# Residual and output tail: where the adaLN gate is applied to the convolution half, with the x2 loads, scratch buffer and semaphores that go with it

A Trainium2 kernel in raw Bass, reviewed for correctness before it was run.

## The reference

~~~python
import jax, jax.numpy as jnp
from jax import lax
import numpy as np
D_MODEL = 1024
BATCH = 1
SEQ = 512
DEPTH = 1
D_MIX = D_MODEL
D_ATTN = D_MIX // 2
D_CONV = D_MIX - D_ATTN
N_HEADS = 8
HEAD_DIM = D_ATTN // N_HEADS
CONV_WIDTH = 3
MOBA_BLOCK = 256
MOBA_TOPK = 3
Q_CHUNK = 64
ROPE_THETA = 10000.0
EPS = 1e-6
NEG = -1e30
kernel_name = "hymba_moba_shortconv_adaln_block"
def rmsnorm(x, g):
    xf = x.astype(jnp.float32)
    y = xf * lax.rsqrt(jnp.mean(xf * xf, axis=-1, keepdims=True) + EPS)
    return (y * g.astype(jnp.float32)).astype(x.dtype)
def rope(t, positions):
    half = HEAD_DIM // 2
    inv_freq = ROPE_THETA ** (-jnp.arange(half, dtype=jnp.float32) / half)
    ang = positions.astype(jnp.float32)[..., None] * inv_freq
    cos = jnp.cos(ang)[:, :, None, :]
    sin = jnp.sin(ang)[:, :, None, :]
    t1 = t[..., :half].astype(jnp.float32)
    t2 = t[..., half:].astype(jnp.float32)
    out = jnp.concatenate([t1 * cos - t2 * sin, t2 * cos + t1 * sin], axis=-1)
    return out.astype(t.dtype)
def moba_attention(q, k, v):
    B, H, S, Dh = q.shape
    nb = -(-S // MOBA_BLOCK)
    s_pad = nb * MOBA_BLOCK
    pad = [(0, 0), (0, 0), (0, s_pad - S), (0, 0)]
    q = jnp.pad(q, pad)
    k = jnp.pad(k, pad)
    v = jnp.pad(v, pad)
    kb = k.reshape(B, H, nb, MOBA_BLOCK, Dh)
    vb = v.reshape(B, H, nb, MOBA_BLOCK, Dh)
    scale = Dh ** -0.5
    n_sel = min(MOBA_TOPK, nb - 1)
    k_mean = jnp.mean(kb.astype(jnp.float32), axis=3)
    n_chunks = s_pad // Q_CHUNK
    q_chunks = q.reshape(B, H, n_chunks, Q_CHUNK, Dh).transpose(2, 0, 1, 3, 4)
    b_ix = jnp.arange(B)[:, None, None]
    h_ix = jnp.arange(H)[None, :, None]
    blk_ids = jnp.arange(nb)
    def chunk(args):
        ci, qc = args
        q_pos = ci * Q_CHUNK + jnp.arange(Q_CHUNK)
        own = (ci * Q_CHUNK) // MOBA_BLOCK
        k_own = lax.dynamic_index_in_dim(kb, own, axis=2, keepdims=False)
        v_own = lax.dynamic_index_in_dim(vb, own, axis=2, keepdims=False)
        k_pos = own * MOBA_BLOCK + jnp.arange(MOBA_BLOCK)
        logit_own = jnp.einsum('bhqd,bhld->bhql', qc, k_own,
                               preferred_element_type=jnp.float32) * scale
        logit_own = jnp.where(k_pos[None, :] <= q_pos[:, None], logit_own, NEG)
        if n_sel == 0:
            p_own = jax.nn.softmax(logit_own, axis=-1).astype(v.dtype)
            return jnp.einsum('bhql,bhld->bhqd', p_own, v_own)
        gate = jnp.einsum('bhqd,bhnd->bhqn', qc.astype(jnp.float32), k_mean)
        gate = jnp.where(blk_ids < own, gate, NEG)
        _, sel = lax.top_k(gate, n_sel)
        valid = sel < own
        sel_flat = sel.reshape(B, H, Q_CHUNK * n_sel)
        k_sel = kb[b_ix, h_ix, sel_flat].reshape(B, H, Q_CHUNK, n_sel, MOBA_BLOCK, Dh)
        v_sel = vb[b_ix, h_ix, sel_flat].reshape(B, H, Q_CHUNK, n_sel, MOBA_BLOCK, Dh)
        logit_past = jnp.einsum('bhqd,bhqnld->bhqnl', qc, k_sel,
                                preferred_element_type=jnp.float32) * scale
        logit_past = jnp.where(valid[..., None], logit_past, NEG)
        logit_past = logit_past.reshape(B, H, Q_CHUNK, n_sel * MOBA_BLOCK)
        logits = jnp.concatenate([logit_past, logit_own], axis=-1)
        p = jax.nn.softmax(logits, axis=-1).astype(v.dtype)
        p_past = p[..., :n_sel * MOBA_BLOCK].reshape(B, H, Q_CHUNK, n_sel, MOBA_BLOCK)
        p_own = p[..., n_sel * MOBA_BLOCK:]
        return (jnp.einsum('bhqnl,bhqnld->bhqd', p_past, v_sel)
                + jnp.einsum('bhql,bhld->bhqd', p_own, v_own))
    out = lax.map(chunk, (jnp.arange(n_chunks), q_chunks))
    out = out.transpose(1, 2, 0, 3, 4).reshape(B, H, s_pad, Dh)
    return out[:, :, :S]
def short_gated_conv(b_gate, c_gate, h, w_conv):
    u = c_gate * h
    y = lax.conv_general_dilated(
        u, w_conv[:, None, :], window_strides=(1,), padding=[(CONV_WIDTH - 1, 0)],
        dimension_numbers=('NWC', 'WIO', 'NWC'), feature_group_count=u.shape[-1])
    return b_gate * y
def setup_inputs(seed: int = 0) -> dict:
    key = jax.random.key(seed)
    ks = jax.random.split(key, 13)
    d_in_cols = 4 * D_ATTN + 4 * D_CONV
    x = jax.random.normal(ks[0], (BATCH, SEQ, D_MODEL), jnp.float32)
    c = jax.random.normal(ks[1], (BATCH, D_MODEL), jnp.float32)
    offsets = jax.random.randint(ks[2], (BATCH, 1), 0, 1024, dtype=jnp.int32)
    positions = jnp.arange(SEQ, dtype=jnp.int32)[None, :] + offsets
    w_ada = jax.random.normal(ks[3], (D_MODEL, 3 * D_MODEL), jnp.float32) * (0.5 * D_MODEL ** -0.5)
    b_ada = 0.01 * jax.random.normal(ks[4], (3 * D_MODEL,), jnp.float32)
    g_norm = 1.0 + 0.02 * jax.random.normal(ks[5], (D_MODEL,), jnp.float32)
    w_in = jax.random.normal(ks[6], (D_MODEL, d_in_cols), jnp.float32) * D_MODEL ** -0.5
    w_conv = jax.random.normal(ks[7], (CONV_WIDTH, D_CONV), jnp.float32) * CONV_WIDTH ** -0.5
    g_attn_out = 1.0 + 0.02 * jax.random.normal(ks[8], (D_ATTN,), jnp.float32)
    g_conv_out = 1.0 + 0.02 * jax.random.normal(ks[9], (D_CONV,), jnp.float32)
    w_out = jax.random.normal(ks[10], (D_MIX, D_MODEL), jnp.float32) * D_MIX ** -0.5
    g_final = 1.0 + 0.02 * jax.random.normal(ks[11], (D_MODEL,), jnp.float32)
    return {"x": x, "c": c, "positions": positions, "w_ada": w_ada, "b_ada": b_ada,
            "g_norm": g_norm, "w_in": w_in, "w_conv": w_conv, "g_attn_out": g_attn_out,
            "g_conv_out": g_conv_out, "w_out": w_out, "g_final": g_final}
def reference(x, c, positions, w_ada, b_ada, g_norm, w_in, w_conv, g_attn_out,
              g_conv_out, w_out, g_final):
    B, S, _ = x.shape
    splits = [D_ATTN, 2 * D_ATTN, 3 * D_ATTN, 4 * D_ATTN,
              4 * D_ATTN + D_CONV, 4 * D_ATTN + 2 * D_CONV, 4 * D_ATTN + 3 * D_CONV]
    for _ in range(DEPTH):
        mod = jax.nn.silu(c) @ w_ada + b_ada
        shift, scale, gate = jnp.split(mod, 3, axis=-1)
        h = rmsnorm(x, g_norm) * (1.0 + scale[:, None, :]) + shift[:, None, :]
        proj = h @ w_in
        q, k, v, z_attn, b_g, c_g, h_c, z_conv = jnp.split(proj, splits, axis=-1)
        q = rope(q.reshape(B, S, N_HEADS, HEAD_DIM), positions).transpose(0, 2, 1, 3)
        k = rope(k.reshape(B, S, N_HEADS, HEAD_DIM), positions).transpose(0, 2, 1, 3)
        v = v.reshape(B, S, N_HEADS, HEAD_DIM).transpose(0, 2, 1, 3)
        y_attn = moba_attention(q, k, v).transpose(0, 2, 1, 3).reshape(B, S, D_ATTN)
        y_attn = rmsnorm(y_attn, g_attn_out) * jax.nn.silu(z_attn)
        y_conv = short_gated_conv(b_g, c_g, h_c, w_conv)
        y_conv = rmsnorm(y_conv, g_conv_out) * jax.nn.silu(z_conv)
        y = jnp.concatenate([y_attn, y_conv], axis=-1) @ w_out
        x = x + gate[:, None, :] * y
    return rmsnorm(x, g_final)
_drawn_inputs = setup_inputs
def setup_inputs(seed=0):
    import zlib
    import numpy as np
    out = dict(_drawn_inputs(seed))
    spreads = {}
    factors = {'b_ada': 6.272, 'g_norm': 7.543, 'g_attn_out': 8.0, 'g_conv_out': 8.0, 'g_final': 2.824}
    for name, (base, spread) in spreads.items():
        noise = np.random.default_rng([zlib.crc32(name.encode()), seed]).standard_normal(out[name].shape)
        drawn = base * np.exp(spread * noise) if base else spread * noise
        out[name] = __import__('jax').numpy.asarray(drawn.astype(out[name].dtype))
    for name, factor in factors.items():
        out[name] = (out[name] * factor).astype(out[name].dtype)
    return out
~~~

## The kernel before

This version passed the check below.

Parts that the change does not touch are left out, as marked.

~~~python
import concourse.bass as bass
from concourse import mybir
from contextlib import ExitStack
F32 = mybir.dt.float32
F32R = mybir.dt.float32r
I32 = mybir.dt.int32
ALU = mybir.AluOpType
ACT = mybir.ActivationFunctionType
P = 128
BANK = 512
HD = 64
TAPS = 3
EPS = 1e-6
MASKED = 1e30
PI = 3.141592653589793
TWO_PI_INV = 1.0 / (2.0 * PI)
ROUND = 1.5 * 2.0 ** 23
PI_BELOW = 3.1415925
C_B, C_GN, C_GA, C_GC, C_WC, C_SIGN, C_INVF, N_PRM = 0, 24, 32, 36, 40, 52, 64, 96
UNITS = ["H0", "B0", "Q1", "K1", "ZC0", "ZA0", "C1", "H1", "B1", "ZC1", "Q2", "K2", "ZA1",
         "C2", "H2", "B2", "Q3", "K3", "ZC2", "C3", "H3", "B3", "ZC3", "ZA2", "ZA3"]
U = {name: n for n, name in enumerate(UNITS)}
NU = len(UNITS)
W_CONV0, W_ATTN0, NSLOT = NU, NU + 4, NU + 8
HEAD_W = 896
# ... lines 26 to 34 left out
def build(nc, x, c, pos, prm_d, ada_d, whead_d, wslots_d, gfin_d, out):
    S, D = x.shape
    KT, TT, NP = D // P, S // P, 4
    assert S == BANK and KT == 8 and TT == 4 and D == 2 * BANK
    NADA = KT + 4
    S_AT = {3: 0, 2: 512, 0: 896, 1: 1024}
    T_AT = {0: 0, 1: 512, 3: 896, 2: 1024}
    S_ORDER = [2, 0, 3, 1]
    TRI = 1280
    SB, TB = [2 * BANK, 5 * BANK], 5 * BANK
    V_BANK = [3, 4, 5, 6]
    PIECES = [(0, 0, 512, 5), (0, 512, 1024, 6), (1, 0, 512, 7), (1, 512, 1024, 4), (2, 0, 512, 1),
              (2, 512, 1024, 0), (3, 0, 512, 2), (3, 512, 768, 3), (3, 768, 1024, 5)]
    gate_d = nc.dram_tensor("gate_row", [P, KT], F32, kind="Internal").ap()
    CONV = PIECES[:7] + [(3, 512, 1024, 3)]
    NC = len(CONV)
    with ExitStack() as ctx:
        cursor = [(nc.sbuf_base + 31) // 32 * 32]
        def at(name, offset, shape, dt=F32):
            return nc.alloc_sbuf_tensor_at(name, [P, *shape], dt, offset=offset)
        def room(size):
# ... lines 56 to 63 left out
        def sem(name):
            return ctx.enter_context(nc.semaphore(name))
        base = cursor[0]
        h_hi = sb("h_hi", [KT, S], F32R)
        h_lo = sb("h_lo", [KT, S], F32R)
        wa_hi = at("wa_hi", base, [4, D], F32R)
        wa_lo = at("wa_lo", base + 16384, [4, D], F32R)
        base = room(6 * 8192)
        w_hi = [at(f"w_hi{i}", base + 8192 * i, [D], F32R) for i in range(6)]
        w_lo = [at(f"w_lo{i}", base + 8192 * i + 4096, [D], F32R) for i in range(6)]
        raw = [sb(f"raw{i}", [D]) for i in range(3)]
        base = cursor[0]
        cos_t, sin_t = sb("cos_t", [S]), sb("sin_t", [S])
        m1, m2 = sb("m1", [S]), sb("m2", [S])
        rq, rk = sb("rq", [S]), sb("rk", [S])
        qd = sb("qd", [2, S], F32R)
        x2 = at("x2", base, [TT, D])
        ang, turns = at("ang", base + 4096, [TT, 32]), at("turns", base + 4096 + 512, [TT, 32])
        posf = at("posf", base + 4096 + 1024, [TT])
        sin_k, cos_k = at("sin_k", base + 8192, [TT, P]), at("cos_k", base + 10240, [TT, P])
        qt = sb("qt", [2, S], F32R)
        base = cursor[0]
        kd = sb("kd", [2, S], F32R)
        sum_junk = at("sum_junk", base, [BANK])
        base = cursor[0]
        kt = sb("kt", [2, S], F32R)
        h32 = at("h32", base, [2, S])
        sq_junk = at("sq_junk", base + 2048, [BANK])
        base = cursor[0]
        v2 = sb("v2", [TT, 8, P], F32R)
        xt = at("xt", base, [TT, D])
        ya_hi, ya_lo = at("ya_hi", base, [NP, S], F32R), at("ya_lo", base + 8192, [NP, S], F32R)
        probs = [sb(f"probs{h}", [TRI]) for h in range(2)]
        pt_hi, pt_lo = sb("pt_hi", [TRI], F32R), sb("pt_lo", [TRI], F32R)
        cz, zc, yc = sb("cz", [S]), sb("zc", [S]), sb("yc", [S])
        u = sb("u", [S + TAPS - 1])
        base = cursor[0]
        yc_hi, yc_lo = sb("yc_hi", [NP, S], F32R), sb("yc_lo", [NP, S], F32R)
        yc_raw, ya_raw = sb("yc_raw", [NP, S]), sb("ya_raw", [NP, S])
        ada = [at(f"ada{i}", base + 8192 * i, [2, D]) for i in range(4)]
        base = cursor[0]
        ytmp, za = sb("ytmp", [S]), sb("za", [S])
        crow = at("crow", base, [D])
        sq = sb("sq", [2, S])
        base = cursor[0]
# ... lines 109 to 129 left out
        ps = ctx.enter_context(nc.psum_tensor("ps", [P, 8 * BANK], F32))
        def bank(b, lo=0, hi=BANK, p0=0, p1=P):
            return ps[p0:p1, b * BANK + lo:b * BANK + hi]
        c_in, pos_in, prm_in, gfin_in = sem("c_in"), sem("pos_in"), sem("prm_in"), sem("gfin_in")
# ... lines 134 to 148 left out
        v_hi, v_lo = sem("v_hi"), sem("v_lo")
        rope_m, rope_r, q_split, k_split, qk_lo = (sem("rope_m"), sem("rope_r"), sem("q_split"), sem("k_split"),
                                                   sem("qk_lo"))
        dup_q, dup_k = sem("dup_q"), sem("dup_k")
        scores, row_min, exps, rec_ok, p_norm = sem("scores"), sem("row_min"), sem("exps"), sem("rec_ok"), sem("p_norm")
        p_tr, p_hi, p_lo, pv_out = sem("p_tr"), sem("p_hi"), sem("p_lo"), sem("pv_out")
        y_tmp, y_attn, za_ok, ya_gated = sem("y_tmp"), sem("y_attn"), sem("za_ok"), sem("ya_gated")
        c_copy, u_ok, tap_ok, y_conv = sem("c_copy"), sem("u_ok"), sem("tap_ok"), sem("y_conv")
        zc_ok, yc_gated = sem("zc_ok"), sem("yc_gated")
        READ_BY = {"C": c_copy, "H": u_ok, "B": y_conv, "ZC": zc_ok, "ZA": za_ok}
        sq_ok = [sem("sqc_ok"), sem("sqa_ok")]
        sq_add = [sem("sqc_add"), sem("sqa_add")]
        ssq_out, ssq_ok, rs_ok = sem("ssq_out"), sem("ssq_ok"), sem("rs_ok")
        y_hi, yc_low_ok, ya_low_ok = sem("y_hi"), sem("yc_low_ok"), sem("ya_low_ok")
        gate_out, gate_in, w_gated = sem("gate_out"), sem("gate_in"), sem("w_gated")
        acc_out, x2_ok, x2_sq, x2_g = [sem("acc_conv"), sem("acc_attn")], sem("x2_ok"), sem("x2_sq"), sem("x2_g")
        part_ok, x2_left = sem("part_ok"), sem("x2_left")
        fin_sum, fin_rs, fin_left, fin_right = sem("fin_sum"), sem("fin_rs"), sem("fin_left"), sem("fin_right")
        def raw_place(r):
            return raw[r % 3], raw_in[r % 3], 16 * (r // 3 + 1)
        def slot_place(n):
            if n >= W_ATTN0:
                return wa_hi[:, n - W_ATTN0, :], wa_lo[:, n - W_ATTN0, :]
            i = (n + 4) % 6
            return w_hi[i][:, :], w_lo[i][:, :]
        def emptied(n):
            kind, p = UNITS[n][:-1], int(UNITS[n][-1])
            if kind in "QK":
                return rope_m, 2 * p + (2 if kind == "K" else 1)
            return READ_BY[kind], p + 1
        def ada_place(j):
            i = j % 4 if j < KT else j % 2
            before = [jj for jj in range(1, j) if (jj % 4 if jj < KT else jj % 2) == i]
            return ada[i], ada_in[i], 16 * (len(before) + 1)
        def group(g):
# ... lines 184 to 188 left out
        def _(sp):
# ... lines 190 to 196 left out
            def load_ada(j):
                dst, arrived, _ = ada_place(j)
                if j >= 4:
                    sp.wait_ge(mod_step, 2 * ((j - 4 if j < 10 else j - 2) + 1))
                sp.dma_start(dst[:, :, :], ada_d[j]).then_inc(arrived, 16)
            sp.dma_start(crow[0:1, :], c).then_inc(c_in, 16)
# ... lines 203 to 215 left out
            def regroup_q(p):
                sp.wait_ge(q_split, p + 1)
                sp.wait_ge(qk_lo, 2 * p + 1)
                sp.wait_ge(scores, 6 * p)
                heads_together(qd, qt, dup_q)
            def regroup_k(p):
                sp.wait_ge(k_split, p + 1)
                sp.wait_ge(qk_lo, 2 * p + 2)
                sp.wait_ge(scores, 6 * p)
                heads_together(kd, kt, dup_k)
            for n in range(NSLOT):
                load_raw(KT + n, wslots_d[n], D)
                if n in (5, 10, 16, 21):
                    regroup_q((5, 10, 16, 21).index(n))
                if n in (5, 10, 17, 22):
                    regroup_k((5, 10, 17, 22).index(n))
                if n in (2, 3, 14, 15):
                    load_ada({2: 8, 3: 9, 14: 10, 15: 11}[n])
                if n == 20:
                    sp.wait_ge(mod_step, 2 * NADA)
                    sp.dma_start(gate_d, gcol[:, :]).then_inc(gate_out, 16)
                if n == NU - 1:
                    sp.wait_ge(gate_out, 16)
                    sp.dma_start(gate[:, :], gate_d.rearrange("p k -> (p k)").partition_broadcast(P)).then_inc(gate_in, 16)
                    sp.wait_ge(mod_step, 2 * NADA)
                    sp.dma_start(gfin[:, :], gfin_d.partition_broadcast(P)).then_inc(gfin_in, 16)
            sp.wait_ge(scores, 3 * 2 * NP)
            for m in range(TT):
                sp.dma_start(x2[:, m, :], x[m * P:(m + 1) * P, :]).then_inc(x2_in[m], 16)
            for m in range(TT - 1):
                sp.wait_ge(fin_left, m + 1)
                sp.wait_ge(fin_right, m + 1)
                sp.dma_start(out[m * P:(m + 1) * P, :], x2[:, m, :]).then_inc(out_done, 16)
            m = TT - 1
            for i, lo in enumerate((BANK, BANK + 2 * P)):
                sp.wait_ge(fin_right, TT + i)
                sp.dma_start(out[m * P:(m + 1) * P, lo:lo + 2 * P], x2[:, m, lo:lo + 2 * P]).then_inc(out_done, 16)
            sp.wait_ge(out_done, 16 * (TT + 1))
            sp.wait_ge(out_left, 32)
        @block.scalar
        def _(act):
            act.wait_ge(c_in, 16)
            nc.scalar.activation(crow[0:1, :], crow[0:1, :], ACT.Silu).then_inc(c_silu, 1)
            def square_x(m):
                act.wait_ge(x_in[m], 16)
                if m:
                    act.wait_ge(x_sq, m)
                nc.scalar.activation(x_junk[:, :], xt[:, m, :], ACT.Square, scale=D ** -0.5,
                                     accum_out=ssx[:, m:m + 1]).then_inc(x_sq, 1)
            def head_w(j):
                src, arrived, count = raw_place(j)
                act.wait_ge(arrived, count)
                if j >= 4:
                    act.wait_ge(chunk_done, j - 3)
                nc.scalar.activation(w_hi[j % 4][:, 0:HEAD_W], src[:, 0:HEAD_W], ACT.Copy).then_inc(hw_hi, 1)
            def slot(n):
                src, arrived, count = raw_place(KT + n)
                act.wait_ge(arrived, count)
                if 2 <= n < 5:
                    act.wait_ge(chunk_done, n + 3)
                elif n == 5:
                    act.wait_ge(head_out, 7)
                elif n >= W_ATTN0:
                    act.wait_ge(unit_out, NU)
                elif n >= 6:
                    act.wait_ge(unit_out, n - 5)
                if n >= W_CONV0:
                    act.wait_ge(w_gated, n - W_CONV0 + 1)
                nc.scalar.activation(slot_place(n)[0], src[:, :], ACT.Copy).then_inc(s_hi, 1)
            square_x(0)
            square_x(1)
            square_x(2)
            act.wait_ge(angle, angle_steps)
            for src, dst in ((ang, sin_k), (turns, cos_k)):
                nc.scalar.activation(dst[:, :, :].rearrange("p m (r f) -> p m r f", r=4),
                                     src[:, :, :].unsqueeze(2).broadcast_to([P, TT, 4, 32]), ACT.Sin).then_inc(trig_k, 1)
            square_x(3)
            act.wait_ge(x_rstd, TT)
            nc.scalar.activation(xt[:, TT - 1, :], xt[:, TT - 1, :], ACT.Copy, scale=rstd[:, TT - 1:TT]).then_inc(x_norm3, 1)
            act.wait_ge(trig_tr, 1)
            nc.scalar.activation(sin_t[:, :], bank(2), ACT.Copy, scale=prm[:, C_SIGN:C_SIGN + 1]).then_inc(trig_ok, 1)
            for j in range(KT):
                if j:
                    head_w(j)
                act.wait_ge(mod_step, 2 * j + 1)
                nc.scalar.activation(gs[:, j:j + 1], acc[:, j:j + 1], ACT.Identity, scale=prm[:, C_GN + j:C_GN + j + 1],
                                     bias=b1[:, j:j + 1]).then_inc(mod_ok, 1)
                act.wait_ge(mod_ok, j + 1)
# ... lines 304 to 309 left out
                if j == 0:
                    nc.scalar.activation(cos_t[:, :], bank(3), ACT.Copy).then_inc(trig_ok, 1)
                nc.scalar.activation(h32[:, j % 2], bank(0), ACT.Identity, scale=gs[:, j:j + 1],
                                     bias=sh[:, j:j + 1]).then_inc(h_ok, 1)
                if j >= KT - 2:
                    slot(j - (KT - 2))
            def q_high(p):
                act.wait_ge(rope_r, 2 * p + 1)
                act.wait_ge(dup_q, 64 * p)
                nc.scalar.activation(qt[:, 0], rq[:, :], ACT.Copy, scale=-(HD ** -0.5)).then_inc(q_split, 1)
            def k_high(p):
                act.wait_ge(rope_r, 2 * p + 2)
                act.wait_ge(dup_k, 64 * p)
                nc.scalar.activation(kt[:, 0], rk[:, :], ACT.Copy).then_inc(k_split, 1)
            def value_high(m):
                act.wait_ge(head_out, 3 + m)
                nc.scalar.activation(v2[:, m, :, 0:HD], bank(V_BANK[m]).rearrange("p (h d) -> p h d", d=HD),
                                     ACT.Copy).then_inc(v_hi, 1)
            def copy_c(p):
                if p == 0:
                    act.wait_ge(head_out, 7)
                else:
                    act.wait_ge(unit_out, U[f"C{p}"] + 1)
                    act.wait_ge(u_ok, p)
                nc.scalar.activation(cz[:, :], bank(7 if p == 0 else U[f"C{p}"] % 2), ACT.Copy).then_inc(c_copy, 1)
            def silu(name):
                n, p = U[name], int(name[2])
                to, ok, used = (zc, zc_ok, yc_gated) if name[1] == "C" else (za, za_ok, ya_gated)
                act.wait_ge(unit_out, n + 1)
                act.wait_ge(used, p)
                nc.scalar.activation(to[:, :], bank(n % 2), ACT.Silu).then_inc(ok, 1)
            def exponents(p, h):
                for n, i in enumerate(S_ORDER):
# ... lines 343 to 347 left out
            def probs_high(p, h):
                act.wait_ge(p_tr, 2 * p + h + 1)
                act.wait_ge(pv_out, 2 * p + h)
                nc.scalar.activation(pt_hi[:, :], ps[:, TB:TB + TRI], ACT.Copy).then_inc(p_hi, 1)
            def other_half(p, h):
                act.wait_ge(pv_out, 2 * p + h + 1)
                act.wait_ge(y_attn, 2 * p)
                src = bank(2, p0=64, p1=128) if h == 0 else bank(3, p0=0, p1=64)
                nc.scalar.activation(ytmp[64 * h:64 * h + 64, :], src, ACT.Copy).then_inc(y_tmp, 1)
            def square_y(g, p):
                if g == 0:
# ... lines 359 to 363 left out
                if p >= 2:
                    act.wait_ge(sq_add[g], p - 1)
                nc.scalar.activation(sqsum[:, g] if p == 0 else sq[:, g], src, ACT.Square).then_inc(sq_ok[g], 1)
            def y_high(g, p):
                if g == 0:
                    act.wait_ge(yc_gated, p + 1)
                    act.wait_ge(mod_step, 2 * NADA)
                else:
                    act.wait_ge(ya_gated, p + 1)
                    act.wait_ge(pv_out, 2 * NP)
                nc.scalar.activation(group(g)[1][:, p], group(g)[0][:, p], ACT.Copy).then_inc(y_hi, 1)
            slot(2)
            value_high(0)
# ... lines 377 to 468 left out
            def square_out(e):
                m, lo, hi, _ = PIECES[e]
                act.wait_ge(x2_ok, NC + e + 1)
                if e:
                    act.wait_ge(x2_sq, e)
                nc.scalar.activation(sq_junk[:, 0:hi - lo], x2[:, m, lo:hi], ACT.Square, scale=D ** -0.5,
                                     accum_out=ss2[:, e:e + 1]).then_inc(x2_sq, 1)
            def scale_left(m):
                act.wait_ge(fin_rs, m + 1)
                act.wait_ge(x2_g, m + 1)
                nc.scalar.activation(x2[:, m, 0:BANK], x2[:, m, 0:BANK], ACT.Copy,
                                     scale=fin[:, m:m + 1]).then_inc(fin_left, 1)
            for e in range(len(PIECES) - 1):
                square_out(e)
                if e in (3, 5, 7):
                    scale_left((e - 3) // 2)
            m = TT - 1
            act.wait_ge(fin_rs, m + 1)
            act.wait_ge(x2_left, 1)
            for lo in (0, 2 * P):
                nc.scalar.activation(x2[:, m, lo:lo + 2 * P], x2[:, m, lo:lo + 2 * P], ACT.Copy, scale=fin[:, m:m + 1]
                                     ).then_inc(fin_left, 1)
            for i, lo in enumerate((0, 2 * P)):
                act.wait_ge(fin_left, TT + i)
                nc.scalar.dma_start(out[m * P:(m + 1) * P, lo:lo + 2 * P], x2[:, m, lo:lo + 2 * P]).then_inc(out_left, 16)
        @block.gpsimd
        def _(pool):
            nc.gpsimd.memset(ident[:, :], 0.0).then_inc(pool_step, 1)
            nc.gpsimd.memset(mask[:, :], 0.0).then_inc(pool_step, 1)
            nc.gpsimd.memset(nhalf[:, :], -0.5).then_inc(pool_step, 1)
            pool.wait_ge(pool_step, 1)
            nc.gpsimd.affine_select(out=ident[:, :], in_=ident[:, :], compare_op=ALU.not_equal, fill=1.0, base=0,
                                    pattern=[[-1, P]], channel_multiplier=1).then_inc(ident_ok, 1)
            pool.wait_ge(pool_step, 3)
            nc.gpsimd.affine_select(out=mask[:, S - P:S], in_=mask[:, S - P:S], compare_op=ALU.is_ge, fill=MASKED,
                                    base=0, pattern=[[-1, P]], channel_multiplier=1).then_inc(mask_ok, 1)
            for m in range(TT):
                pool.wait_ge(x_sq, m + 1)
                nc.gpsimd.tensor_scalar(ssx_e[:, m:m + 1], ssx[:, m:m + 1], EPS, None, ALU.add).then_inc(pool_step, 1)
                pool.wait_ge(pool_step, 4 + m)
                nc.gpsimd.tensor_tensor(rstd[:, m:m + 1], ssx_e[:, m:m + 1], nhalf[:, 0:1], ALU.pow
                                        ).then_inc(x_rstd, 1)
            def slot(n):
                src = raw_place(KT + n)[0]
                hi, lo = slot_place(n)
                pool.wait_ge(s_hi, n + 1)
                nc.gpsimd.tensor_tensor(lo, src[:, :], hi.bitcast(F32), ALU.subtract).then_inc(s_lo, 1)
            def add_square(g, p):
                pool.wait_ge(sq_ok[g], p + 1)
                if p >= 2:
                    pool.wait_ge(sq_add[g], p - 1)
                nc.gpsimd.tensor_tensor(sqsum[:, g], sqsum[:, g], sq[:, g], ALU.add).then_inc(sq_add[g], 1)
            def y_rstd(g):
                pool.wait_ge(ssq_ok, g + 1)
                nc.gpsimd.tensor_tensor(rsy[:, g, :], ssy[:, g, :], nhalf[:, 0:TT], ALU.pow).then_inc(rs_ok, 1)
            def y_low(p):
                pool.wait_ge(y_hi, p + 1)
# ... lines 526 to 563 left out
            for m in range(TT):
                if m < TT - 1:
                    pool.wait_ge(x2_sq, 2 * m + 1)
                    if m == 0:
                        pool.wait_ge(gfin_in, 16)
                    nc.gpsimd.tensor_tensor(x2[:, m, 0:BANK], x2[:, m, 0:BANK], gfin[:, 0:BANK], ALU.mult
                                            ).then_inc(x2_g, 1)
                pool.wait_ge(fin_sum, m + 1)
                nc.gpsimd.tensor_tensor(fin[:, m:m + 1], fin_e[:, m:m + 1], nhalf[:, 0:1], ALU.pow
                                        ).then_inc(fin_rs, 1)
        @block.vector
        def _(dve):
# ... lines 576 to 584 left out
            nc.vector.scalar_tensor_tensor(out=b1[:, :], in0=prm[:, C_B + KT:C_B + 2 * KT], scalar=1.0,
                                           in1=prm[:, C_GN:C_GN + KT], op0=ALU.add, op1=ALU.mult).then_inc(b1_ok, 1)
            nc.vector.tensor_copy(posf[:, :], posi[:, :]).then_inc(b1_ok, 1)
            dve.wait_ge(b1_ok, 2)
# ... lines 589 to 597 left out
            step(nc.vector.scalar_tensor_tensor(out=turns[:, :, :], in0=ang[:, :, :], scalar=-1.0,
                                                in1=ang[:, :, :], op0=ALU.mult, op1=ALU.min))
            nc.vector.tensor_scalar(turns[:, :, :], turns[:, :, :], PI / 2, None, ALU.add).then_inc(angle, 1)
            def mod_half(j, two):
                if j == 0:
# ... lines 603 to 623 left out
            def scale_x(m):
                dve.wait_ge(x_rstd, m + 1)
                nc.vector.tensor_scalar(xt[:, m, :], xt[:, m, :], rstd[:, m:m + 1], None, ALU.mult).then_inc(x_norm, 1)
            scale_x(0)
            scale_x(1)
# ... lines 629 to 634 left out
            for i in range(2):
                nc.vector.tensor_copy(c_bc[:, i * BANK:(i + 1) * BANK], bank(4 + i)).then_inc(cb_ok, 1)
            for j in range(KT):
                if j:
                    for two in range(2):
                        mod_half(j, two)
                dve.wait_ge(hw_hi if j else hw_hi0, j if j else 1)
                nc.vector.tensor_tensor(w_lo[j % 4][:, 0:HEAD_W], raw_place(j)[0][:, 0:HEAD_W],
                                        w_hi[j % 4][:, 0:HEAD_W].bitcast(F32), ALU.subtract).then_inc(hw_lo, 1)
# ... lines 644 to 647 left out
            def rope(name):
# ... lines 649 to 664 left out
                nc.vector.tensor_tensor(m2[0:64, :], bank(b, p0=64, p1=128), sin_t[64:128, :], ALU.mult)
                nc.vector.tensor_tensor(m2[64:128, :], bank(b, p0=0, p1=64), sin_t[0:64, :], ALU.mult).then_inc(rope_m, 1)
                dve.wait_ge(rope_m, count + 1)
                nc.vector.tensor_tensor(to[:, :], m1[:, :], m2[:, :], ALU.add).then_inc(rope_r, 1)
            def q_low(p):
                dve.wait_ge(q_split, p + 1)
# ... lines 671 to 684 left out
            def conv_taps(p):
                dve.wait_ge(c_copy, p + 1)
                dve.wait_ge(unit_out, U[f"H{p}"] + 1)
                if p == 0:
                    dve.wait_ge(u0_ok, 1)
                nc.vector.tensor_tensor(u[:, TAPS - 1:], cz[:, :], bank(U[f"H{p}"] % 2), ALU.mult).then_inc(u_ok, 1)
                dve.wait_ge(u_ok, p + 1)
                if p:
# ... lines 693 to 702 left out
            def conv_out(p):
                dve.wait_ge(tap_ok, 3 * p + 3)
                dve.wait_ge(unit_out, U[f"B{p}"] + 1)
                nc.vector.tensor_tensor(yc[:, :], yc[:, :], bank(U[f"B{p}"] % 2), ALU.mult).then_inc(y_conv, 1)
            def conv_gated(p):
                dve.wait_ge(zc_ok, p + 1)
                dve.wait_ge(y_conv, p + 1)
                nc.vector.scalar_tensor_tensor(out=yc_raw[:, p], in0=yc[:, :], scalar=prm[:, C_GC + p:C_GC + p + 1],
                                               in1=zc[:, :], op0=ALU.mult, op1=ALU.mult).then_inc(yc_gated, 1)
            def least(p, h):
                if p == 0 and h == 0:
# ... lines 714 to 716 left out
                for n, i in enumerate(S_ORDER):
                    if n != 1:
                        dve.wait_ge(scores, 6 * p + 2 * max(n, 1) + h - 1)
                    a, w = S_AT[i], P * (i + 1)
                    e = 4 * h + n
                    dve.tensor_tensor_reduce(probs[h][:, a:a + w], mask[:, S - w:S], ps[:, SB[h] + a:SB[h] + a + w], 1.0,
                                             3.0e38, ALU.add, ALU.min, rmin[:, e:e + 1]).then_inc(row_min, 1)
            def normalise(p, h):
                dve.wait_ge(exps, 8 * p + 4 * h + 4)
# ... lines 726 to 737 left out
            def join_halves(p, h):
                dve.wait_ge(y_tmp, 2 * p + h + 1)
                a, b = 64 * h, 64 * h + 64
                nc.vector.tensor_tensor(ya_raw[a:b, p], ytmp[a:b, :], bank(2 + h, p0=a, p1=b), ALU.add).then_inc(y_attn, 1)
            def attn_gated(p):
                dve.wait_ge(za_ok, p + 1)
                dve.wait_ge(sq_ok[1], p + 1)
                dve.wait_ge(y_attn, 2 * p + 2)
                nc.vector.scalar_tensor_tensor(out=ya_raw[:, p], in0=ya_raw[:, p], scalar=prm[:, C_GA + p:C_GA + p + 1],
                                               in1=za[:, :], op0=ALU.mult, op1=ALU.mult).then_inc(ya_gated, 1)
            def y_sums(g):
                dve.wait_ge(ssq_out, g + 1)
                b = (4, 3)[g]
                nc.vector.tensor_scalar(ssy[:, g, :], bank(b, 0, TT), 1.0 / (NP * P), EPS, ALU.mult, ALU.add
                                        ).then_inc(ssq_ok, 1)
            def gate_rows(n):
                src, arrived, count = raw_place(KT + n)
                dve.wait_ge(arrived, count)
                if n == W_CONV0:
                    dve.wait_ge(gate_in, 16)
                nc.vector.tensor_tensor(src[:, :], src[:, :], gate[:, :], ALU.mult).then_inc(w_gated, 1)
            rope("Q0")
            rope("K0")
            value_low(0)
            value_low(1)
            q_low(0)
            k_low(0)
            value_low(2)
            value_low(3)
            conv_taps(0)
            conv_out(0)
            rope("Q1")
            least(0, 0)
            least(0, 1)
# ... lines 772 to 812 left out
            rope("Q3")
            q_low(3)
            probs_low(2, 0)
            rope("K3")
            join_halves(2, 0)
            probs_low(2, 1)
            k_low(3)
            conv_gated(2)
            join_halves(2, 1)
            least(3, 0)
            least(3, 1)
            conv_taps(3)
            normalise(3, 0)
            conv_out(3)
            normalise(3, 1)
            gate_rows(W_CONV0)
            gate_rows(W_CONV0 + 1)
            probs_low(3, 0)
            conv_gated(3)
            gate_rows(W_CONV0 + 2)
            attn_gated(2)
            gate_rows(W_CONV0 + 3)
            join_halves(3, 0)
            probs_low(3, 1)
            gate_rows(W_ATTN0)
            join_halves(3, 1)
            attn_gated(3)
            def y_low(p):
                dve.wait_ge(y_hi, NP + p + 1)
                nc.vector.tensor_tensor(ya_lo[:, p], ya_raw[:, p], ya_hi[:, p].bitcast(F32), ALU.subtract
                                        ).then_inc(ya_low_ok, 1)
            def residual(g, e):
                m, lo, hi, b = (CONV, PIECES)[g][e]
                i = NC * g + e
                dve.wait_ge(acc_out[g], e + 1)
                if g == 0 and e % 2 == 0:
                    dve.wait_ge(x2_in[m], 16)
                if e == 0:
                    dve.wait_ge(rs_ok, g + 1)
                if g:
                    dve.wait_ge(x2_ok, NC)
                nc.vector.scalar_tensor_tensor(out=x2[:, m, lo:hi], in0=bank(b, 0, hi - lo), scalar=rsy[:, g, m:m + 1],
                                               in1=x2[:, m, lo:hi], op0=ALU.mult, op1=ALU.add).then_inc(x2_ok, 1)
            for p in range(3):
                y_low(p)
            gate_rows(W_ATTN0 + 1)
            y_sums(0)
            gate_rows(W_ATTN0 + 2)
            for e in range(NC):
                residual(0, e)
                if e == 1:
                    y_sums(1)
                    y_low(3)
                    gate_rows(W_ATTN0 + 3)
            def sum_out(m):
                e = 2 * m
                dve.wait_ge(x2_sq, e + 2)
                nc.vector.tensor_scalar(fin_e[:, m:m + 1], ss2[:, e:e + 1], ss2[:, e + 1:e + 2], EPS,
                                        ALU.add, ALU.add).then_inc(fin_sum, 1)
            def scale_right(m):
                dve.wait_ge(fin_rs, m + 1)
                if m == 0:
                    dve.wait_ge(gfin_in, 16)
                nc.vector.scalar_tensor_tensor(out=x2[:, m, BANK:], in0=x2[:, m, BANK:], scalar=fin[:, m:m + 1],
                                               in1=gfin[:, BANK:], op0=ALU.mult, op1=ALU.mult).then_inc(fin_right, 1)
            for e in range(len(PIECES)):
                if e == 8:
                    dve.wait_ge(x2_sq, 8)
                    nc.vector.tensor_scalar(ss2[:, 12:13], ss2[:, 6:7], ss2[:, 7:8], EPS, ALU.add, ALU.add).then_inc(part_ok, 1)
                residual(1, e)
                if e in (2, 4, 6):
                    sum_out((e - 2) // 2)
                if e in (3, 5, 7):
                    scale_right((e - 3) // 2)
            m, lo, hi, _ = PIECES[-1]
            dve.wait_ge(part_ok, 1)
            dve.wait_ge(x2_ok, NC + len(PIECES))
            dve.tensor_tensor_reduce(sum_junk[:, 0:hi - lo], x2[:, m, lo:hi], x2[:, m, lo:hi], 1.0 / D, ss2[:, 12:13], ALU.mult,
                                     ALU.add, fin_e[:, m:m + 1]).then_inc(fin_sum, 1)
            dve.wait_ge(x2_sq, 7)
            nc.vector.tensor_tensor(x2[:, m, 0:BANK], x2[:, m, 0:BANK], gfin[:, 0:BANK], ALU.mult).then_inc(x2_left, 1)
            dve.wait_ge(fin_rs, TT)
            for lo in (BANK, BANK + 2 * P):
                nc.vector.scalar_tensor_tensor(out=x2[:, m, lo:lo + 2 * P], in0=x2[:, m, lo:lo + 2 * P], scalar=fin[:, m:m + 1],
                                               in1=gfin[:, lo:lo + 2 * P], op0=ALU.mult, op1=ALU.mult).then_inc(fin_right, 1)
        @block.tensor
        def _(pe):
            def mm3(o, a_hi, a_lo, b_hi, b_lo, start, stop):
                nc.tensor.matmul(o, a_hi, b_lo, start=start, stop=False)
                nc.tensor.matmul(o, a_lo, b_hi, start=False, stop=False)
                return nc.tensor.matmul(o, a_hi, b_hi, start=False, stop=stop)
            pe.wait_ge(ones_ok, 1)
            pe.wait_ge(c_silu, 1)
            for i in range(2):
                nc.tensor.matmul(bank(4 + i), ones[0:1, :], crow[0:1, i * BANK:(i + 1) * BANK], start=True, stop=True
                                 ).then_inc(cb_out, 1)
            pe.wait_ge(ident_ok, 1)
            pe.wait_ge(mask_ok, 1)
            def keep_warm(w):
                nc.tensor.matmul(bank(7, 0, w), ident[:, :], mask[:, 0:w], start=True, stop=True)
            keep_warm(BANK)
            pe.wait_ge(trig_k, 2)
# ... lines 915 to 941 left out
            def head_chunk(j):
                pe.wait_ge(hw_hi if j else hw_hi0, j if j else 1)
                pe.wait_ge(hhi_ok, j + 1)
                operands = list(head_operands(j))
# ... lines 946 to 992 left out
            def score(p):
# ... lines 994 to 1002 left out
                for n, i in enumerate(S_ORDER):
                    w = P * (i + 1)
                    t = slice(i * P, (i + 1) * P)
                    for term, (a, b) in enumerate(((1, 0), (0, 1), (0, 0))):
                        for h in range(2):
# ... lines 1008 to 1010 left out
                            if n and term == 2:
                                ins.then_inc(scores, 1)
            def transpose_probs(p, h):
                pe.wait_ge(p_norm, 2 * p + h + 1)
# ... lines 1015 to 1033 left out
            def y_squares(g):
                b = (4, 3)[g]
                pe.wait_ge(sq_add[g], NP - 1)
                pe.wait_ge(y_attn, 2 * NP)
                for m in range(TT):
                    t = slice(m * P, (m + 1) * P)
                    ins = nc.tensor.matmul(bank(b, m, m + 1), sqsum[:, g, t], ones[:, 0:1], start=True, stop=True)
                ins.then_inc(ssq_out, 1)
            def project(g, e, pairs=range(4)):
# ... lines 1043 to 1052 left out
                if NP - 1 in pairs:
                    ins.then_inc(acc_out[g], 1)
            unit("H0")
            unit("B0")
# ... lines 1057 to 1098 left out
            values(3, 1)
            for p in range(NP):
                project(0, 0, [p])
                project(0, 1, [p])
            y_squares(0)
            project(0, 2)
            y_squares(1)
            pe.wait_ge(ssq_ok, 1)
            project(0, 3)
            pe.wait_ge(za_ok, 3)
            project(0, 4)
            pe.wait_ge(za_ok, 4)
            project(0, 5)
            pe.wait_ge(y_attn, 2 * NP - 1)
            project(0, 6)
            pe.wait_ge(ssq_ok, 2)
            project(0, 7)
            pe.wait_ge(x2_ok, 2)
            for p in range(NP):
                project(1, 0, [p])
                project(1, 1, [p])
            for e in range(2, len(PIECES)):
                pe.wait_ge(x2_ok, e + 1)
                project(1, e)
_INS = ["x", "c", "positions", "w_ada", "b_ada", "g_norm", "w_in", "w_conv", "g_attn_out", "g_conv_out",
        "w_out", "g_final"]
def host_layout(v):
    import numpy as np
    D, A = 1024, 512
    w_in, w_ada = v["w_in"], v["w_ada"]
    start = {"Q": 0, "K": A, "V": 2 * A, "ZA": 3 * A, "B": 4 * A, "C": 5 * A, "H": 6 * A, "ZC": 7 * A}
    def cols(name):
        kind, p = name[:-1], int(name[-1])
        n = np.arange(P)
        if kind in "QK":
            n = (n // 32 % 2) * 64 + (n // 64) * 32 + n % 32
        return start[kind] + p * P + n
    def columns(a):
# ... lines 1137 to 1161 left out
def kernel(**inputs):
# ... lines 1163 to 1168 left out
    for name, a in given:
        a = np.ascontiguousarray(a)
        arrays[f"in_{name}"] = a
        args.append(nc.dram_tensor(f"in_{name}", a.shape, mybir.dt.from_np(a.dtype), kind="ExternalInput").ap())
    args.append(nc.dram_tensor("out_0", inputs["x"].shape[1:], F32, kind="ExternalOutput").ap())
# ... lines 1174 to 1177 left out
~~~

## The change

The convolution half of `w_out` no longer waits for the gate row: its weights are split into high and low parts as they arrive. The gate is applied afterwards, when `residual(0, e)` takes the projection out of PSUM into a new two-slot buffer `om` and then adds that to `x2`. PE can reuse a bank as soon as `om_ok` says that PSUM has been read, without waiting for the add. The `x2` loads are issued earlier, and the multiplication of the last row block's left half by `g_final` moves off the tail into `om[:, 0]`.

~~~diff
--- before.py
+++ after.py
@@ -83,9 +83,9 @@
         sin_k, cos_k = at("sin_k", base + 8192, [TT, P]), at("cos_k", base + 10240, [TT, P])
         qt = sb("qt", [2, S], F32R)
         base = cursor[0]
         kd = sb("kd", [2, S], F32R)
-        sum_junk = at("sum_junk", base, [BANK])
+        om = at("om", base, [2, BANK])
         base = cursor[0]
         kt = sb("kt", [2, S], F32R)
         h32 = at("h32", base, [2, S])
         sq_junk = at("sq_junk", base + 2048, [BANK])
@@ -160,9 +160,9 @@
         sq_add = [sem("sqc_add"), sem("sqa_add")]
         ssq_out, ssq_ok, rs_ok = sem("ssq_out"), sem("ssq_ok"), sem("rs_ok")
         y_hi, yc_low_ok, ya_low_ok = sem("y_hi"), sem("yc_low_ok"), sem("ya_low_ok")
         gate_out, gate_in, w_gated = sem("gate_out"), sem("gate_in"), sem("w_gated")
-        acc_out, x2_ok, x2_sq, x2_g = [sem("acc_conv"), sem("acc_attn")], sem("x2_ok"), sem("x2_sq"), sem("x2_g")
+        acc_out, om_ok, x2_ok, x2_sq, x2_g = [sem("acc_conv"), sem("acc_attn")], sem("om_ok"), sem("x2_ok"), sem("x2_sq"), sem("x2_g")
         part_ok, x2_left = sem("part_ok"), sem("x2_left")
         fin_sum, fin_rs, fin_left, fin_right = sem("fin_sum"), sem("fin_rs"), sem("fin_left"), sem("fin_right")
         def raw_place(r):
             return raw[r % 3], raw_in[r % 3], 16 * (r // 3 + 1)
@@ -233,16 +233,17 @@
                     load_ada({2: 8, 3: 9, 14: 10, 15: 11}[n])
                 if n == 20:
                     sp.wait_ge(mod_step, 2 * NADA)
                     sp.dma_start(gate_d, gcol[:, :]).then_inc(gate_out, 16)
+                if n == W_ATTN0:
+                    sp.wait_ge(scores, 3 * 2 * NP)
+                    for m in range(TT):
+                        sp.dma_start(x2[:, m, :], x[m * P:(m + 1) * P, :]).then_inc(x2_in[m], 16)
                 if n == NU - 1:
                     sp.wait_ge(gate_out, 16)
                     sp.dma_start(gate[:, :], gate_d.rearrange("p k -> (p k)").partition_broadcast(P)).then_inc(gate_in, 16)
                     sp.wait_ge(mod_step, 2 * NADA)
                     sp.dma_start(gfin[:, :], gfin_d.partition_broadcast(P)).then_inc(gfin_in, 16)
-            sp.wait_ge(scores, 3 * 2 * NP)
-            for m in range(TT):
-                sp.dma_start(x2[:, m, :], x[m * P:(m + 1) * P, :]).then_inc(x2_in[m], 16)
             for m in range(TT - 1):
                 sp.wait_ge(fin_left, m + 1)
                 sp.wait_ge(fin_right, m + 1)
                 sp.dma_start(out[m * P:(m + 1) * P, :], x2[:, m, :]).then_inc(out_done, 16)
@@ -276,12 +277,11 @@
                 elif n == 5:
                     act.wait_ge(head_out, 7)
                 elif n >= W_ATTN0:
                     act.wait_ge(unit_out, NU)
+                    act.wait_ge(w_gated, n - W_ATTN0 + 1)
                 elif n >= 6:
                     act.wait_ge(unit_out, n - 5)
-                if n >= W_CONV0:
-                    act.wait_ge(w_gated, n - W_CONV0 + 1)
                 nc.scalar.activation(slot_place(n)[0], src[:, :], ACT.Copy).then_inc(s_hi, 1)
             square_x(0)
             square_x(1)
             square_x(2)
@@ -485,9 +485,9 @@
             m = TT - 1
             act.wait_ge(fin_rs, m + 1)
             act.wait_ge(x2_left, 1)
             for lo in (0, 2 * P):
-                nc.scalar.activation(x2[:, m, lo:lo + 2 * P], x2[:, m, lo:lo + 2 * P], ACT.Copy, scale=fin[:, m:m + 1]
+                nc.scalar.activation(x2[:, m, lo:lo + 2 * P], om[:, 0, lo:lo + 2 * P], ACT.Copy, scale=fin[:, m:m + 1]
                                      ).then_inc(fin_left, 1)
             for i, lo in enumerate((0, 2 * P)):
                 act.wait_ge(fin_left, TT + i)
                 nc.scalar.dma_start(out[m * P:(m + 1) * P, lo:lo + 2 * P], x2[:, m, lo:lo + 2 * P]).then_inc(out_left, 16)
@@ -752,9 +752,9 @@
                                         ).then_inc(ssq_ok, 1)
             def gate_rows(n):
                 src, arrived, count = raw_place(KT + n)
                 dve.wait_ge(arrived, count)
-                if n == W_CONV0:
+                if n == W_ATTN0:
                     dve.wait_ge(gate_in, 16)
                 nc.vector.tensor_tensor(src[:, :], src[:, :], gate[:, :], ALU.mult).then_inc(w_gated, 1)
             rope("Q0")
             rope("K0")
@@ -824,15 +824,11 @@
             conv_taps(3)
             normalise(3, 0)
             conv_out(3)
             normalise(3, 1)
-            gate_rows(W_CONV0)
-            gate_rows(W_CONV0 + 1)
             probs_low(3, 0)
             conv_gated(3)
-            gate_rows(W_CONV0 + 2)
             attn_gated(2)
-            gate_rows(W_CONV0 + 3)
             join_halves(3, 0)
             probs_low(3, 1)
             gate_rows(W_ATTN0)
             join_halves(3, 1)
@@ -842,18 +838,25 @@
                 nc.vector.tensor_tensor(ya_lo[:, p], ya_raw[:, p], ya_hi[:, p].bitcast(F32), ALU.subtract
                                         ).then_inc(ya_low_ok, 1)
             def residual(g, e):
                 m, lo, hi, b = (CONV, PIECES)[g][e]
-                i = NC * g + e
                 dve.wait_ge(acc_out[g], e + 1)
                 if g == 0 and e % 2 == 0:
                     dve.wait_ge(x2_in[m], 16)
                 if e == 0:
                     dve.wait_ge(rs_ok, g + 1)
-                if g:
+                if g == 0:
+                    if e >= 2:
+                        dve.wait_ge(x2_ok, e - 1)
+                    o = om[:, e % 2, 0:hi - lo]
+                    nc.vector.scalar_tensor_tensor(out=o, in0=bank(b, 0, hi - lo), scalar=rsy[:, g, m:m + 1],
+                                                   in1=gate[:, lo:hi], op0=ALU.mult, op1=ALU.mult).then_inc(om_ok, 1)
+                    dve.wait_ge(om_ok, e + 1)
+                    nc.vector.tensor_tensor(x2[:, m, lo:hi], x2[:, m, lo:hi], o, ALU.add).then_inc(x2_ok, 1)
+                else:
                     dve.wait_ge(x2_ok, NC)
-                nc.vector.scalar_tensor_tensor(out=x2[:, m, lo:hi], in0=bank(b, 0, hi - lo), scalar=rsy[:, g, m:m + 1],
-                                               in1=x2[:, m, lo:hi], op0=ALU.mult, op1=ALU.add).then_inc(x2_ok, 1)
+                    nc.vector.scalar_tensor_tensor(out=x2[:, m, lo:hi], in0=bank(b, 0, hi - lo), scalar=rsy[:, g, m:m + 1],
+                                                   in1=x2[:, m, lo:hi], op0=ALU.mult, op1=ALU.add).then_inc(x2_ok, 1)
             for p in range(3):
                 y_low(p)
             gate_rows(W_ATTN0 + 1)
             y_sums(0)
@@ -883,15 +886,16 @@
                 if e in (2, 4, 6):
                     sum_out((e - 2) // 2)
                 if e in (3, 5, 7):
                     scale_right((e - 3) // 2)
+                if e == 6:
+                    dve.wait_ge(x2_ok, NC + 7)
+                    nc.vector.tensor_tensor(om[:, 0, :], x2[:, 3, 0:BANK], gfin[:, 0:BANK], ALU.mult).then_inc(x2_left, 1)
             m, lo, hi, _ = PIECES[-1]
             dve.wait_ge(part_ok, 1)
             dve.wait_ge(x2_ok, NC + len(PIECES))
-            dve.tensor_tensor_reduce(sum_junk[:, 0:hi - lo], x2[:, m, lo:hi], x2[:, m, lo:hi], 1.0 / D, ss2[:, 12:13], ALU.mult,
+            dve.tensor_tensor_reduce(om[:, 1, 0:hi - lo], x2[:, m, lo:hi], x2[:, m, lo:hi], 1.0 / D, ss2[:, 12:13], ALU.mult,
                                      ALU.add, fin_e[:, m:m + 1]).then_inc(fin_sum, 1)
-            dve.wait_ge(x2_sq, 7)
-            nc.vector.tensor_tensor(x2[:, m, 0:BANK], x2[:, m, 0:BANK], gfin[:, 0:BANK], ALU.mult).then_inc(x2_left, 1)
             dve.wait_ge(fin_rs, TT)
             for lo in (BANK, BANK + 2 * P):
                 nc.vector.scalar_tensor_tensor(out=x2[:, m, lo:lo + 2 * P], in0=x2[:, m, lo:lo + 2 * P], scalar=fin[:, m:m + 1],
                                                in1=gfin[:, lo:lo + 2 * P], op0=ALU.mult, op1=ALU.mult).then_inc(fin_right, 1)
@@ -1112,14 +1116,14 @@
             pe.wait_ge(y_attn, 2 * NP - 1)
             project(0, 6)
             pe.wait_ge(ssq_ok, 2)
             project(0, 7)
-            pe.wait_ge(x2_ok, 2)
+            pe.wait_ge(om_ok, 2)
             for p in range(NP):
                 project(1, 0, [p])
                 project(1, 1, [p])
             for e in range(2, len(PIECES)):
-                pe.wait_ge(x2_ok, e + 1)
+                pe.wait_ge(om_ok, e + 1)
                 project(1, e)
 _INS = ["x", "c", "positions", "w_ada", "b_ada", "g_norm", "w_in", "w_conv", "g_attn_out", "g_conv_out",
         "w_out", "g_final"]
 def host_layout(v):
~~~

## The check

The check is the build for the chip, then a run in the instruction-level simulator with its race detector on. The run must end, and the outputs must be finite and agree with the reference within bounds. The ways it can end:

A. it passes
B. a data race: two accesses to the same memory (SBUF, PSUM or DRAM) that nothing orders, a PSUM bank conflict among them
C. a semaphore race: a wait that different increments can meet, or an increment or clear that is not ordered with a wait and can change what the wait sees
D. deadlock or hang: instructions wait on each other for ever, whether the build finds the cycle, the simulator stops, or the run times out
E. NaN or inf turns up in an output or on the way
F. wrong values: finite, but they differ from the reference by more than the check allows
G. a read of memory that was never written or still holds another tile's data, or an access out of bounds
H. the build refuses the kernel: no space, an operand or instruction that the hardware rules do not allow, or a check of the builder such as low-precision accumulation
I. the chip stops the program with an error

## The review, before the run

**Counts of the new semaphore (highest risk).** `om_ok` has one producer: the `g == 0` branch of `residual`, `...op0=ALU.mult, op1=ALU.mult).then_inc(om_ok, 1)`. It runs under `for e in range(NC)`. `CONV = PIECES[:7] + [(3, 512, 1024, 3)]`, so `NC` is 8 and `om_ok` ends at 8. The `else` branch increments only `x2_ok`.

The consumers are:
- DVE `dve.wait_ge(om_ok, e + 1)` for e = 0..7 needs 1..8, which is met.
- PE `pe.wait_ge(om_ok, 2)` before `project(1, 0)` and `project(1, 1)` is met. Banks 5 and 6 have been read by then.
- PE `for e in range(2, len(PIECES)): pe.wait_ge(om_ok, e + 1)`. `PIECES` has 9 entries, so e = 2..8 and the thresholds are 3..9.

For e = 2..7 the thresholds 3..8 match the conv reads of banks 7, 4, 1, 0, 2, 3. For e = 8 the wait is `om_ok >= 9`, which nothing can supply.

The old wait was on `x2_ok`, which runs through both groups to 17. Its ninth increment was `residual(1, 0)`, the last reader of bank 5 before `(3, 768, 1024, 5)` writes it again. Moving the loop to `om_ok` dropped that meaning: the ninth event still exists only as `x2_ok >= NC + 1`.

**What then stops.** PE never issues `project(1, 8)`, so `acc_out[1]` stays at 8. DVE can pass `x2_sq >= 8`, then blocks in `residual(1, 8)` at `dve.wait_ge(acc_out[g], e + 1)`, needing 9. The final `fin_sum` never comes. Pool waits on `fin_sum >= 4`, ACT on `fin_rs >= 4`, and SP on the last `fin_right`. No other engine can release PE. This is the unsatisfiable semaphore wait that the Trainium skill, "Debugging Trainium Hangs", lists first among causes.

**Could something fail earlier?**
- `om` over `kd`: both are 4096 bytes. The first `om` write follows `acc_out[0] >= 1`, which PE raises after its last score matmul, and also `x2_in[0]`, which SP issues after `scores >= 24`. Safe.
- `om` slot reuse: `dve.wait_ge(x2_ok, e - 1)` covers the add of e − 2. The read after write is covered by `om_ok >= e + 1`. Safe.
- `om[:, 0]` at e == 6: `residual(1, ...)` has already waited for `x2_ok >= 8`, so all conv adds are done. `x2_ok >= NC + 7` covers the source written by `residual(1, 6)`. ACT's square only reads that source. Safe.
- Early `x2` load: it covers `cos_t` through `qd`, 16384 bytes. `scores >= 24` is all of 4 × 6. SP has already waited on the rope splits and `qk_lo` in `regroup_q` and `regroup_k`. Safe.
- SP blocking at n = 29: the raw loads left are attention slots 30..32, and `score(3)` does not need them. No cycle.
- `w_gated`: four `gate_rows` calls, and ACT waits for 1..4. Matches.
- Conv slots 25..28: they still wait `unit_out >= n - 5` for their `w_hi` slot. The Pool subtraction follows `s_hi`. Safe.
- `gate` reads in `residual(0)`: DVE waited on `gate_in` in `gate_rows(W_ATTN0)`. Columns `lo:hi` agree with the gated weight columns used before. No shown write overwrites `gate`.
- PSUM: each conv bank is read before `om_ok` rises, and PE writes it only afterwards. No bank conflict up to e = 7.
- Numerics: the gate is multiplied in fp32 after the sum instead of before. The difference is rounding only.

Least trust: `pe.wait_ge(om_ok, e + 1)` at e = 8. It should keep `x2_ok >= NC + 1` for the reuse of bank 5.

A 2%, B 2%, C 1%, D 92%, E 0.5%, F 1%, G 0.5%, H 0.5%, I 0.5%

Forecast: D.

## The result

The version deadlocked.

~~~text
DeadlockException: Deadlock detected!
simulate(): machine quiescent with 6 timeline(s) still parked — deadlock:
  core 0 I-1538: parked on SemWait { wait: SyncWait { sync_type: semaphore, id: 196, ant_name: Some("acc_attn"), wait_mode: sem_ge_imm, wait_value: Some(9), wait_reg: None }, receive_overhead_ns: 11 }
  core 0 I-3102: parked on SemWait { wait: SyncWait { sync_type: semaphore, id: 197, ant_name: Some("om_ok"), wait_mode: sem_ge_imm, wait_value: Some(9), wait_reg: None }, receive_overhead_ns: 12 }
  core 0 I-3123: parked on DeviceAcquire { device: Engine { engine: Pool, component: WAIT_STAGE }, role: OTHER, parts: DeviceParts { mask: 65535, mode: 0 } }
  core 0 I-326: parked on SemWait { wait: SyncWait { sync_type: semaphore, id: 206, ant_name: Some("fin_right"), wait_mode: sem_ge_imm, wait_value: Some(4), wait_reg: None }, receive_overhead_ns: 0 }
  core 0 I-791: parked on SemWait { wait: SyncWait { sync_type: semaphore, id: 204, ant_name: Some("fin_rs"), wait_mode: sem_ge_imm, wait_value: Some(4), wait_reg: None }, receive_overhead_ns: 4 }
  core 0 I-936: parked on SemWait { wait: SyncWait { sync_type: semaphore, id: 203, ant_name: Some("fin_sum"), wait_mode: sem_ge_imm, wait_value: Some(4), wait_reg: None }, receive_overhead_ns: 35 }
  Core 0: PE is stuck at I-3102 (EventSemaphore, just before kernel.py:905): om_ok (Sem197) is 8 and must be >= 9. Everything found on this core that adds to it has run; DVE I-1492 (TensorScalarPtr, kernel.py:851) is the last in program order.
  Core 0: ACT is stuck at I-791 (EventSemaphore, just before kernel.py:489): fin_rs (Sem204) is 3 and must be >= 4. PL I-936 (TensorTensor, kernel.py:572) would add 1, but PL is stuck at it.
  Core 0: PL is stuck at I-936 (TensorTensor, kernel.py:572): fin_sum (Sem203) is 3 and must be >= 4. DVE I-3203 (ISA, kernel.py:896) would add 1, but comes 4 instructions after I-1538, where DVE is stuck.
  Core 0: SP is stuck at I-326 (DMACopy, kernel.py:253): fin_right (Sem206) is 3 and must be >= 4. DVE I-1544 (TensorScalarPtr, kernel.py:900) would add 1, but comes 5 instructions after I-1538, where DVE is stuck; 1 more instruction would add to it.
  Core 0: DVE is stuck at I-1538 (EventSemaphore, just before kernel.py:857): acc_attn (Sem196) is 8 and must be >= 9. PE I-3120 (Matmult, kernel.py:907) would add 1, but comes 15 instructions after I-3102, where PE is stuck.
~~~

## The repair

A later version passed the same check. Against the failing version:

~~~diff
--- before.py
+++ after.py
@@ -1116,19 +1116,19 @@
             pe.wait_ge(y_attn, 2 * NP - 1)
             project(0, 6)
             pe.wait_ge(ssq_ok, 2)
             project(0, 7)
             pe.wait_ge(om_ok, 2)
             for p in range(NP):
                 project(1, 0, [p])
                 project(1, 1, [p])
             for e in range(2, len(PIECES)):
-                pe.wait_ge(om_ok, e + 1)
+                pe.wait_ge(*((om_ok, e + 1) if e < NC else (x2_ok, NC + 1)))
                 project(1, e)
 _INS = ["x", "c", "positions", "w_ada", "b_ada", "g_norm", "w_in", "w_conv", "g_attn_out", "g_conv_out",
         "w_out", "g_final"]
 def host_layout(v):
     import numpy as np
     D, A = 1024, 512
     w_in, w_ada = v["w_in"], v["w_ada"]
     start = {"Q": 0, "K": A, "V": 2 * A, "ZA": 3 * A, "B": 4 * A, "C": 5 * A, "H": 6 * A, "ZC": 7 * A}
     def cols(name):
~~~

## Why

The cause is one wait in PE's last loop: `for e in range(2, len(PIECES)): pe.wait_ge(om_ok, e + 1)`. `PIECES` has nine entries, so `e` runs from 2 to 8 and the thresholds from 3 to 9.

The only line that raises `om_ok` is in the `g == 0` branch of `residual`: `op0=ALU.mult, op1=ALU.mult).then_inc(om_ok, 1)`. It runs once per trip of `for e in range(NC)`. `CONV` is `PIECES[:7]` plus one entry, so `NC` is 8 and `om_ok` stops at 8. The `else` branch, which serves the attention group, raises only `x2_ok`. The ninth value does not exist.

Before the change the loop waited on `x2_ok`. That semaphore counts both groups and ends at 8 + 9 = 17, so a threshold of 9 meant "`residual(1, 0)` has run". The change moved the loop to a semaphore that counts one group but kept the bound of the other.

In code order, PE issues `project(1, 7)`, which brings `acc_attn` to 8, then the wait `om_ok >= 9`, then `project(1, 8)`. DVE issues all eight conv residuals, then `residual(1, 0)` to `residual(1, 7)`, then the `part_ok` step, then the wait for `acc_out[1] >= 9` in `residual(1, 8)`.

PE parks for good, because no instruction left to run could raise `om_ok`. DVE then waits for PE's `project(1, 8)`. This is less a circle than a wait without a supplier, with the other engines hanging from it.

The tool agrees: "om_ok (Sem197) is 8 and must be >= 9. Everything found on this core that adds to it has run". DVE stands at `acc_attn` 8 of 9.

The remaining values follow. `sum_out` and `scale_right` have each run three times, so `fin_sum`, `fin_rs` and `fin_right` are all 3, and Pool, ACT and SP each wait for 4.

The repair changes one line: `pe.wait_ge(*((om_ok, e + 1) if e < NC else (x2_ok, NC + 1)))`. For `e` = 2 to 7 the thresholds 3 to 8 stay and can be met. For `e` = 8 PE waits for `x2_ok >= 9`.

Eight of those increments are the conv adds. The ninth is `residual(1, 0)`, which waits for `acc_attn >= 1`, raised by `project(1, 0)`, and for `rs_ok >= 2` and `x2_ok >= 8`. It ran in the failing run too, since DVE got as far as `residual(1, 8)` without `project(1, 8)`. So the wait can be met.

It is a cure and not a silencing. Both `PIECES[0]` and `PIECES[8]` use bank 5, and `residual(1, 0)` is the attention group's read of bank 5 before `project(1, 8)` writes it. The restored wait orders exactly that pair. Deleting the wait, or capping it at `om_ok >= 8`, would also end the hang but would leave the pair without this order (not run).

The repair leaves untouched the earlier `x2` loads, `om` over `kd`, the smaller set of `gate_rows` calls, the `w_gated` counts and the new place of `x2_left`. The repaired version passed the same check with all of them, so they are not part of this fault.

Not settled: which source line I-3123 belongs to, the Pool timeline parked on `WAIT_STAGE`. Whether the change gains time is not shown either.

## On a chip

The code has no ninth increment of `om_ok`, so PE would wait for ever on a chip too and the execute would end in a timeout. The Trainium skill, "Debugging Trainium Hangs", names an unsatisfiable semaphore wait among the causes of kernel hangs. No run on a chip is shown.

## The review in hindsight

The review was right, and the deciding step was to set two loop bounds side by side. The producer runs over `range(NC)` with `NC` = 8, and the consumer over `range(2, len(PIECES))` with nine entries. From that came "For e = 8 the wait is `om_ok >= 9`, which nothing can supply", which is the tool's own statement about I-3102.

It also asked what the ninth `x2_ok` had meant, and so reached `x2_ok >= NC + 1`, the wait that the repair uses.

One detail is loose: "SP on the last `fin_right`". SP stood at `fin_right >= 4`, the first of its two final waits; `TT + i` gives 4 and then 5. The forecast does not depend on it.

## What to carry to other kernels

When a wait moves from a semaphore that counts two phases to one that counts a single phase, write down the final value of the new semaphore and compare it with every threshold of the loop, the last trip above all. Two lists of nearly equal length, here 8 and 9 entries, can hide the one threshold that cannot be met.

For such a threshold, find which event the old count stood for and wait for that event. Here it was the read of a PSUM bank that the last piece uses again.
